# A change to a kernel

A Trainium2 kernel in raw Bass. Each change is traced through the code before it is run; then its result is given, and at the end why.

## The inputs

From the reference program:

~~~python
D_MODEL = 1024
BATCH = 1
SEQ = 256
DEPTH = 2
N_MIXERS = 2
N_A = (DEPTH + 1) // 2
N_B = DEPTH // 2
D_FF = 2816
LRU_WIDTH = D_MODEL
LRU_HEADS = 16
LRU_HEAD_DIM = LRU_WIDTH // LRU_HEADS
LRU_C = 8.0
CONV_WIDTH = 4
SG_WIDTH = D_MODEL
SG_HEADS = 8
SG_HEAD_DIM = SG_WIDTH // SG_HEADS
CHUNK = 128
NORM_EPS = 1e-6
N_META = 16
ATT_HEAD_DIM = 64
ATT_HEADS = D_MODEL // ATT_HEAD_DIM
ATT_KV_HEADS = ATT_HEADS // 8
ATT_WIDTH = ATT_HEADS * ATT_HEAD_DIM
ATT_KV_WIDTH = ATT_KV_HEADS * ATT_HEAD_DIM
WINDOW = 128
ATT_BLOCK = 128
ROT_DIM = ATT_HEAD_DIM // 4
ROPE_THETA = 500000.0
M_HEADS = 4
M_V_DIM = D_MODEL // M_HEADS
M_QK_DIM = M_V_DIM // 2
M_WIDTH = M_HEADS * M_V_DIM
M_QK_WIDTH = M_HEADS * M_QK_DIM
CHUNK_2 = 64
CONV_K = 4
MIX_WIDTH = ATT_WIDTH + M_WIDTH
SPLIT_SIZES = (ATT_WIDTH, ATT_KV_WIDTH, ATT_KV_WIDTH, ATT_WIDTH,
               M_QK_WIDTH, M_QK_WIDTH, M_WIDTH, M_HEADS, M_HEADS, M_WIDTH, M_WIDTH)
IN_WIDTH = sum(SPLIT_SIZES)
EPS = 1e-6
def setup_inputs(seed=0):
    out = dict(first_inputs(seed))
    for name, value in second_inputs(seed + 1).items():
        if name != "x":
            out[name + "_2"] = value
    return out
def setup_inputs(seed=0):
    import zlib
    import numpy as np
    out = dict(_drawn_inputs(seed))
    spreads = {}
    factors = {'rec_gate_a_b': 8.0,
     'rec_gate_x_b': 8.0,
     'sg_v_norm': 3.509,
     'norm_g_2': 8.0,
     'attn_q_norm_g_2': 8.0,
     'attn_k_norm_g_2': 8.0,
     'attn_sink_2': 8.0,
     'mlstm_conv_b_2': 46.096,
     'mlstm_b_i_2': 64.0,
     'mlstm_out_norm_g_2': 8.0}
    for name, (base, spread) in spreads.items():
        noise = np.random.default_rng([zlib.crc32(name.encode()), seed]).standard_normal(out[name].shape)
        drawn = base * np.exp(spread * noise) if base else spread * noise
        out[name] = __import__('jax').numpy.asarray(drawn.astype(out[name].dtype))
    for name, factor in factors.items():
        out[name] = (out[name] * factor).astype(out[name].dtype)
    return out
~~~

## The kernel

This version passes the check below. Parts that the changes do not touch are left out, as marked.

~~~python
import numpy as np
import concourse.bass as bass
from concourse import mybir
from contextlib import ExitStack
P = 128
D = 1024
NC8 = D // P
SEQ = 256
META = 16
L = META + SEQ
FF = 2816
NF = FF // P
DEPTH = 2
KU = 4
CU = 256
RING = 4
LEAD = 3
EPS = 1e-6
NEG = -1e30
BIG = 1e30
# ... lines 21 to 27 stand in the diff
TAIL = 16
FULL = 80
VZ = 5 * DH
NR = 2 * (NC8 + 1)
# ... lines 32 to 38 stand in the diff
    CONST_AT[_n] = _at
    _at += _w
CONST_ALL = _at
def constants():
    c = {n: np.zeros((P, w), np.float32) for n, w in CONST_W.items()}
    i = np.arange(P)
    c["ident"][i, i] = 1
    c["tri"][:] = i[:, None] <= i[None, :]
    def hidden(q, k):
        return ~((k <= q) & ((k < META) | (q - k < P)))
    c["amask"][:, :P] = NEG * hidden(i[:, None], i[None])
    c["amask"][:, P:] = NEG * hidden(P + i[:, None], np.arange(2 * P)[None])
# ... lines 51 to 60 stand in the diff
    for hd in range(ATT_H):
        r = hd % 2 * DH + hd % 8 // 2 * TAIL
        c["tail_head"][r:r + TAIL, hd] = 1
    inv = (500000.0 ** (-np.arange(0, ROT, 2, dtype=np.float32) / ROT)).astype(np.float32)
    ang = np.arange(L, dtype=np.float32)[None] * inv[:, None]
    c["cos"][:] = 1
# ... lines 67 to 80 stand in the diff
        PAR[_n] = (_t, _r, _k)
        _r += _k
EIGHT_TILES = ("rec_out", "sg_out")
PE_ADDS = ("rec_out",)
def plan():
    units, pairs, phases = [], [], {}
    def phase(name, src, layer, rows, cols):
        ub, pb = len(units), len(pairs)
# ... lines 89 to 95 left out
        both = [(p, kn) for p in range(len(cols)) for kn in ks]
        if name in EIGHT_TILES:
            both.sort(key=lambda b: b[1][0])
# ... lines 99 to 127 left out
    _, pb, npairs = PHASES[name]
# ... lines 129 to 189 left out
def build_stack(nc: bass.Bass, consts, x, ffn1_norm, ffn1_w_in, ffn1_w_out, mix_norm, ffn2_norm, ffn2_w_in, ffn2_w_out,
# ... lines 191 to 196 left out
    MUL, ADD, SUB, MAX, MIN = ALU.mult, ALU.add, ALU.subtract, ALU.max, ALU.min
# ... lines 198 to 201 left out
    with ExitStack() as ctx:
        def sb(name, shape, dt=fp32):
            return ctx.enter_context(nc.sbuf_tensor(name, shape, dt))
        def sem(name):
            return ctx.enter_context(nc.semaphore(name))
# ... lines 207 to 218 left out
        par_rows = sb("par_rows", [P, 2, P])
# ... lines 220 to 234 left out
        bank = [ctx.enter_context(nc.psum_tensor(f"bank{i}", [P, 512], fp32)) for i in range(8)]
        ffn_b = pre[:, :, 3:3 + SEQ]
        def cst(name, rows=P):
            return con[0:rows, CONST_AT[name]:CONST_AT[name] + CONST_W[name]]
        ident, tri = cst("ident"), cst("tri")
# ... lines 240 to 245 left out
        def pcol(name, k, rows=P):
            t, r, _ = PAR[name]
            return par[0:rows, t, r + k:r + k + 1]
        at = [0]
        def region(slots, width=L):
            o = at[0]
            at[0] += slots * width
            assert at[0] <= WORK_SLOTS * L, at[0]
            return work[:, o:o + slots * width].rearrange("p (c n) -> p c n", n=width)
# ... lines 255 to 261 left out
        ws_raw, ws_t, bs_all = region(NC8, P), region(NC8, P), region(NC8, P)
        at[0] = mixer_at
        sg_u, sg_v, sg_s = (region(NC8, SEQ) for _ in range(3))
        v_tok = region(2, D)
        sg_r = region(8, 2)
        at[0] = 0
        q = region(NC8)
        qk_at = at[0]
        qk = region(NC8)
        k_att, k_swap, v_att = region(1)[:, 0], region(1)[:, 0], region(1)[:, 0]
        mv = region(NC8)
        mvt = region(3, D)
        prob = region(2, AW)
        score = region(2, MW)
        norm_at = at[0]
        norms = region(4, NT * NR)
        pt = region(2, AW)
        own_at = at[0]
# ... lines 280 to 286 stand in the diff
        qsq = score[:, :, 0:L]
        qc, qs = pt[:, :, 0:L], prob[:, :, 0:L]
        r_t = region(1)[:, 0]
        att_s = region(12, 4)
        g_row = region(6)
# ... lines 292 to 297 stand in the diff
        pt_at = norm_at - MW
        def wide_qk(c, a):
            return work[:, qk_at + c * L + a:qk_at + c * L + a + FULL]
        def wide_pt(at_):
            return work[:, pt_at + at_:pt_at + at_ + FULL]
        n_sq = pt[:, :, 0:L]
        gate_x, gate_t = prob[:, :, 0:L], region(2)
        exp_b, m_b = gate_t[:, 0, :], gate_t[:, 1, :]
        g_x2 = cos_g
        sinks = sb("sinks", [P, DEPTH * ATT_H])
        sink_tail = sb("sink_tail", [P, 2 * DEPTH])
        neg_sinks = sb("neg_sinks", [P, DEPTH * ATT_H])
# ... lines 310 to 312 left out
        meta_t_x = k_att[:, 0:NC8 * META]
        xrow = work[:, 0:3 * D].rearrange("p (t n) -> p t n", n=D)
        orow = work[:, 0:2 * D].rearrange("p (t n) -> p t n", n=D)
        w_loaded = [sem(f"w_loaded{i}") for i in range(RING)]
        hi_made = sem("hi_made")
        lo_made = sem("lo_made")
        unit_done = sem("unit_done")
        first_done = sem("first_done")
        tile_read = sem("tile_read")
        act_hi = sem("act_hi")
        act_ready = sem("act_ready")
        act_new = sem("act_new")
        silu_done, gate_scaled, low_copied, halves_added = (
            sem(n) for n in ("silu_done", "gate_scaled", "low_copied", "halves_added"))
        meta_loaded, meta_t, meta_read, padded = (sem(n) for n in ("meta_loaded", "meta_t", "meta_read", "padded"))
        par_loaded, con_loaded, blk_loaded, sg_loaded, first_par = (
            sem(n) for n in ("par_loaded", "con_loaded", "blk_loaded", "sg_loaded", "first_par"))
        x_loaded = [sem(f"x_loaded{half}") for half in range(2)]
        ones_set, zero_set, cleared = sem("ones_set"), sem("zero_set"), sem("cleared")
        par_t, par_ready, xt_done, xt_read, xt_late, x_squared, h_squared, sq_added = (
            sem(n) for n in ("par_t", "par_ready", "xt_done", "xt_read", "xt_late", "x_squared", "h_squared", "sq_added"))
        sq_done, last_sq, sum_done, rms_done = sem("sq_done"), sem("last_sq"), sem("sum_done"), sem("rms_done")
        pool_ch, dch, ach = sem("pool_ch"), sem("dch"), sem("ach")
        meta_x, meta_hi, fin_sq, fin_sum, final_r, h_final = (
            sem(n) for n in ("meta_x", "meta_hi", "fin_sq", "fin_sum", "final_r", "h_final"))
        decay_e, decay_v = sem("decay_e"), sem("decay_v")
        conv_new, gates_mm, gates_sig, gated_in, ax_new, a2_new, mult2, mult_new = (
            sem(n) for n in ("conv_new", "gates_mm", "gates_sig", "gated_in", "ax_new", "a2_new", "mult2", "mult_new"))
        rec_gelu, rec_bx, scanned, conv_tap0, gate_one = (
            sem(n) for n in ("rec_gelu", "rec_bx", "scanned", "conv_tap0", "gate_one"))
# ... lines 343 to 350 stand in the diff
        kx_mm, kx_read, k_swapped = sem("kx_mm"), sem("kx_read"), sem("k_swapped")
        s_mm, s_max, s_exp, s_rec, s_prob0, s_prob = (
            sem(n) for n in ("s_mm", "s_max", "s_exp", "s_rec", "s_prob0", "s_prob"))
        s_tr, s_pt, s_pv, s_out = sem("s_tr"), sem("s_pt"), sem("s_pv"), sem("s_out")
        g_nx, g_e, g_cm, g_exp = sem("g_nx"), sem("g_e"), sem("g_cm"), sem("g_exp")
        tap0, conv2_new, qk_tanh, qk_new, mt_tr, mt_read = (
            sem(n) for n in ("tap0", "conv2_new", "qk_tanh", "qk_new", "mt_tr", "mt_read"))
        m_qk, m_arg_new, m_exp_new, m_pt_new = (
            sem(n) for n in ("m_qk", "m_arg_new", "m_exp_new", "m_pt_new"))
        m_num, m_sq, m_den, m_ms, ms_read = sem("m_num"), sem("m_sq"), sem("m_den"), sem("m_ms"), sem("ms_read")
        cum_loaded, floor_loaded, rows_stored = sem("cum_loaded"), sem("floor_loaded"), sem("rows_stored")
        gate_rows = nc.dram_tensor("gate_rows", (DEPTH, M_H, 2, L), fp32, kind="Internal").ap()
        m_dsq, m_root, m_sb, m_hm, m_taken = sem("m_dsq"), sem("m_root"), sem("m_sb"), sem("m_hm"), sem("m_taken")
        gate_act, ot_tr, stored = sem("gate_act"), sem("ot_tr"), sem("stored")
        ot_read = [sem(f"ot_read{g}") for g in range(4)]
# ... lines 366 to 388 left out
        def _(sp):
            t, r, k = PAR["ffn1_norm"]
            sp.dma_start(par_rows[r:r + k, t, :], ffn1_norm.rearrange("l (c p) -> (l c) p", p=P)).then_inc(first_par, 16)
            sp.dma_start(con[:, 0:P], consts[:, 0:P]).then_inc(con_loaded, 16)
            rows = dict(ffn1_norm=ffn1_norm, ffn2_norm=ffn2_norm, mix_norm=mix_norm,
# ... lines 394 to 402 left out
            def parameters():
                for n, src in srcs.items():
                    t, r, k = PAR[n]
                    sp.dma_start(par_rows[r:r + k, t, :], src).then_inc(par_loaded, 16)
                for n, src in (("attn_q_norm_g_2", attn_q_norm_g_2), ("attn_k_norm_g_2", attn_k_norm_g_2)):
# ... lines 408 to 413 stand in the diff
                    sp.wait_ge(lo_made, wait)
                sp.dma_start(raw[:, U % RING, 0:n, :], src).then_inc(w_loaded[U % RING], 16)
            small = [(ws_raw[:, :, :], sg_w_s[0].rearrange("h p q -> p h q")),
                     (bs_all[:, :, :], sg_b_s[0].rearrange("(o h) p -> o h p", o=1).broadcast_to((P, NC8, P))),
                     (sinks[:, :], attn_sink_2.rearrange("(o l) h -> o (l h)", o=1).broadcast_to((P, DEPTH * ATT_H)))]
            for g, src in enumerate((mlstm_b_i_2, mlstm_b_f_2)):
                small.append((gbias[:, g * DEPTH:(g + 1) * DEPTH], src.rearrange("l h -> h l")))
            for l in range(DEPTH):
                heads = attn_sink_2[l].rearrange("(g c e) -> g e c", g=2, e=2)
                for g in range(2):
                    for e in range(2):
                        src = heads[g, e].rearrange("(c o) -> c o", o=1).broadcast_to((4, TAIL))
                        dst = sink_tail[e * DH:(e + 1) * DH, 2 * l + g:2 * l + g + 1]
                        for c in range(4):
                            small.append((dst[c * TAIL:(c + 1) * TAIL, :], src[c:c + 1, :].rearrange("c t -> t c")))
            small.append((con[:, P:CONST_ALL], consts[:, P:CONST_ALL]))
            assert 16 * len(small) == SG_LOADS
            def straight(name, first=0):
                ub, pb, npairs = PHASES[name]
                for p in range(first, npairs):
                    for U in units_before(name, p):
                        src, l, k0, n, c0 = UNITS[U]
                        a = dram[src][l]
                        if name == "out01":
                            for dst, s_ in small[2 * (U - ub):2 * (U - ub) + 2]:
                                sp.dma_start(dst, s_).then_inc(sg_loaded, 16)
                        if name.startswith("mif"):
                            sp.wait_ge(lo_made, U - RING + 1)
# ... lines 442 to 448 left out
            def gate_up(name):
# ... lines 450 to 454 left out
                if ub == 0:
                    sp.dma_start(xrow[0:META, 2, :], meta_2).then_inc(meta_loaded, 16)
# ... lines 457 to 461 left out
            sp.wait_ge(zero_set, 1)
# ... lines 463 to 480 left out
            for g, (c0, n, ts) in enumerate(OUT_GROUPS):
                sp.wait_ge(ot_read[g], 1)
                for t in ts:
                    cols = slice(c0 * P, (c0 + n) * P)
                    sp.dma_start(out[0, t * P:(t + 1) * P, cols], orow[:, t, cols]).then_inc(stored, 16)
            sp.wait_ge(stored, 16 * 6)
# ... lines 487 to 494 left out
        def _(pe):
            mm = nc.tensor.matmul
# ... lines 497 to 502 left out
            def unit(U, k0, n, pair, npair_off, xs, N, first, last, ready, off, tiles=2, wide_x=False,
# ... lines 504 to 507 left out
                def bank_free(m):
                    T = 2 * pair + m
                    if T in BANK_OF:
# ... lines 511 to 513 left out
                        if BANK_OF[T] < 4:
                            pe.wait_ge(tile_read, T - 7)
                    elif T in FIRST_BANK and isinstance(off, int) and off == 0:
                        pe.wait_ge(tile_read, T - 7)
                    elif not isinstance(off, int):
                        pe.wait_ge(halves_added, TURNED[T] - 3 + tile_off(off))
                    elif not (T - 3 + off // 2 <= 0):
                        pe.wait_ge(tile_read, T - 3 + tile_off(off))
# ... lines 522 to 556 left out
            def norm_sum(n, T0):
                pe.wait_ge(sq_done, n)
                if n not in ACT_SQUARED:
                    mm(bank[4][:, T0:L], ones[:, :], sumsq[:, T0:L], start=True, stop=True).then_inc(sum_done, 1)
# ... lines 561 to 563 left out
                mm(bank[4][:, T0:L], ones[:, :], rms[:, T0:L], start=False, stop=True).then_inc(sum_done, 1)
# ... lines 565 to 601 left out
            nc.tensor.transpose(bank[0][:, 0:16], par_rows[0:16, 0, :], ident[0:16, 0:16]).then_inc(par_t, 1)
            pe.wait_ge(par_ready, 1)
            for c in range(NC8):
                if c % 4 == 0:
                    pe.wait_ge(x_loaded[c // 4], 32)
                for t in range(2):
                    i_ = nc.tensor.transpose(bank[c][:, t * P:(t + 1) * P], xrow[:, t, c * P:(c + 1) * P], ident)
# ... lines 609 to 611 left out
            def sum_of_x():
                pe.wait_ge(x_squared, 2)
                pe.wait_ge(xt_late, 4)
                for t in range(2):
                    i_ = mm(bank[4][:, META + t * P:META + (t + 1) * P], x_sums[:, t:t + 1].broadcast_to((P, P)), ident,
# ... lines 617 to 623 stand in the diff
                    i_ = nc.tensor.transpose(bank[6][:, c * META:(c + 1) * META], xrow[0:META, 2, c * P:(c + 1) * P],
                                             ident[0:META, 0:META])
                i_.then_inc(meta_t, 1)
                for t in range(2):
                    rows = sum(k for (tt, _, k) in PAR.values() if tt == t)
                    i_ = nc.tensor.transpose(bank[5][:, t * P:t * P + rows], par_rows[0:rows, t, :], ident[0:rows, 0:rows])
# ... lines 630 to 632 left out
            def gate_products(p):
                for c in (2 * p, 2 * p + 1):
# ... lines 635 to 637 left out
                    mm(bank[4 + c % 4][:, 0:SEQ], blocks_a[:, c, :], rec_x[:, c, :], start=True, stop=True)
                    mm(bank[4 + c % 4][:, SEQ:2 * SEQ], blocks_x[:, c, :], rec_x[:, c, :], start=True,
# ... lines 640 to 701 left out
            def rows_of(g, pb):
                c0, n, ts = OUT_GROUPS[g]
                pe.wait_ge(tile_read, 2 * pb + c0 + n)
# ... lines 705 to 709 left out
            k_pad = ((k_up[:, 0, :], k_swap), (k_up[:, 1, :], k_att))
            def v_pad(g, e, t):
                at_ = DH + 2 * DH * g - DH * e
                return va_z[:, t, at_:at_ + P]
            for l in range(DEPTH):
                I0 = len(ITEMS) * l
                def turn(c):
                    n = 9 * l + c
                    if c == 0:
# ... lines 719 to 721 left out
                        for t, (a, b) in enumerate(LT):
                            w = max(b - a, FULL)
                            mm(bank[4][0:w, 3 * NR + t:3 * NR + t + 1], rms_wide[:, a:a + w], ident[:, 0:1], start=True, stop=True)
                    pe.wait_ge(qsq_new, n + 1)
                    for t, (a, b) in enumerate(LT):
                        at = NR * t + 2 * c
# ... lines 728 to 741 stand in the diff
                        mm(bank[7][:, 0:L], cst("k_rows"), r_t, start=True, stop=True)
                        mm(bank[7][:, L:L + NR], cst("tail_rows"), norms[:, 3, 2 * NR:3 * NR], start=True,
                           stop=True).then_inc(rt_mm, 1)
                        return
                    pe.wait_ge(rs_new, l + 1)
                    for t, (a, b) in enumerate(LT):
                        i_ = tr(bank[4][0:NR, P + a:P + b], norms[0:b - a, 3, NR * t:NR * (t + 1)], ident[0:b - a, 0:b - a])
                    i_.then_inc(rt_mm, 1)
                def kx():
                    pe.wait_ge(q_ready, 9 * (l + 1))
                    for t, (a, b) in enumerate(LT):
                        tr(bank[5][0:b - a, t * P:(t + 1) * P], v_att[:, a:b], ident)
                    pe.wait_ge(g_exp, l + 1)
                    for t, (a, b) in enumerate(LT):
                        for w, r in enumerate((3,)):
                            at = 3 * P + 8 * t + 4 * w
                            i_ = tr(bank[5][0:b - a, at:at + 4], g_row[0:4, r, a:b], ident[0:4, 0:4])
                    i_.then_inc(kx_mm, 1)
                def att(v):
# ... lines 761 to 811 left out
                def mvt_chunk(c):
                    n = NC8 * l + c
                    pe.wait_ge(tile_read, 2 * PHASES[f"mv{l}"][1] + c + 1)
# ... lines 815 to 819 left out
                def ml(hd, stage):
# ... lines 821 to 833 left out
                    if stage == 1:
# ... lines 835 to 840 left out
                        for w in range(2):
                            for t, (a, b) in enumerate(LT):
                                at = (2 * hd + w) * P
                                mm(bank[6 + w][:, a:L], mvt[:, t, at:at + P], m_pt[:, MOFF[t]:MOFF[t] + L - a],
                                   start=t == 0, stop=t == 2)
                        for t, (a, b) in enumerate(LT):
                            i_ = mm(bank[4][:, a:L], ones[:, :], m_pt[:, MOFF[t]:MOFF[t] + L - a], start=t == 0, stop=t == 2)
                        i_.then_inc(m_num, 1)
                    if stage == 2:
                        pe.wait_ge(m_sq, n + 1)
# ... lines 851 to 857 stand in the diff
                    if l == 0 and u[0] == 1:
                        pe.wait_ge(fin_sum, 1)
                        mm(bank[5][:, 0:L], ones[:, :], fin_sum_t, start=True, stop=False)
                        pe.wait_ge(fin_sq, NC8)
                        mm(bank[5][:, 0:L], ones[:, :], mv[:, NC8 - 1, :], start=False, stop=False)
                        pe.wait_ge(sq_done, 6)
                        mm(bank[5][:, 0:L], epsc[:, 0:1].broadcast_to((P, P)), sumsq[:, 0:L], start=False,
                           stop=True).then_inc(sum_done, 1)
                        mm(bank[4][:, META:L], ones[:, :], sumsq[:, META:L], start=True, stop=True).then_inc(sum_done, 1)
# ... lines 867 to 869 left out
                    for kind, n in steps[early(steps):]:
                        do[kind](n)
                    u[0] += 1
                def early(steps):
                    return int([k for k, _ in steps[0:2]] == ["att", "att"])
# ... lines 875 to 897 left out
        def _(act):
# ... lines 899 to 934 left out
            def low_half(pr, m, i):
# ... lines 936 to 939 left out
                T = 2 * pr + m
                b = FIRST_BANK.get(T, T % 4) if isinstance(i, int) else T % 4
                nc.scalar.copy(ffn_b[:, m, :], bank[b][:, SEQ:2 * SEQ]).then_inc(low_copied, 1)
            def gate_turn(pb, ub, i, first=None):
# ... lines 944 to 955 left out
                for m in range(2):
                    act.wait_ge(tile_read, 2 * pb + m + 1 + o4)
# ... lines 958 to 962 left out
                for m in range(2):
                    act.wait_ge(tile_read, 2 * pb + 2 + m + 1 + o4)
                    if isinstance(i, int):
                        dst = xview(y_hi, 2 * i + m, SEQ)
                    else:
                        dst = y_hi[:, bass.ds(i * (2 * SEQ) + m * SEQ, SEQ)]
                        act.wait_ge(tile_read, 1)
                    nc.scalar.copy(dst, ffn_h[:, m, :]).then_inc(act_hi, 1)
# ... lines 971 to 975 left out
            def out_phase(name, g, N=SEQ, T0=META, before=None, sq=False, split=None, second=None):
                ub, pb, npairs = PHASES[name]
                for p in range(npairs):
# ... lines 979 to 988 left out
                    if name in PE_ADDS:
                        for m in range(2):
                            T = 2 * (pb + p) + m
# ... lines 992 to 995 left out
                            nc.scalar.copy(h[:, 2 * p + m, META:L], bank[BANK_OF[T]][:, 0:SEQ]).then_inc(tile_read, 1)
                    for m in range(2):
                        c = 2 * p + m
                        act.wait_ge(tile_read, 2 * (pb + p) + m + 1)
# ... lines 1000 to 1010 left out
            for half in range(2):
                cols = slice(half * 4 * P, (half + 1) * 4 * P)
                for t in range(2):
                    act.dma_start(xrow[:, t, cols], x[0, t * P:(t + 1) * P, cols]).then_inc(x_loaded[half], 16)
# ... lines 1015 to 1044 left out
            def taps0(p):
                for c in (2 * p, 2 * p + 1):
                    act.wait_ge(tile_read, 2 * pb + c + 1)
                    activation(rec_x[:, c, :], rec_p[:, c, 0:SEQ], ACT.Identity, scale=pcol("rec_conv_w", c),
                               bias=pcol("rec_conv_b", c)).then_inc(conv_tap0, 1)
# ... lines 1050 to 1077 left out
            def gelu(c, n):
                act.wait_ge(tile_read, 2 * (pb + 4) + c + n)
# ... lines 1080 to 1124 left out
            for p in range(4):
# ... lines 1126 to 1128 left out
                for m in range(2):
                    c = 2 * p + m
                    act.wait_ge(tile_read, 2 * pb + c + 1)
# ... lines 1132 to 1137 left out
            for p in range(4):
# ... lines 1139 to 1146 left out
                for m in range(2):
                    c = 2 * p + m
                    act.wait_ge(tile_read, 2 * pb + c + 1)
                    activation(sg_u[:, c, :], sg_u[:, c, :], ACT.Gelu_apprx_tanh).then_inc(sg_gelu, 1)
            out_phase("sg_out", lambda c: pcol("ffn2_norm", NC8 + c), before=lambda: upper2(range(6, 8)))
            in_phase("in12", 5)
            def final_split(c):
# ... lines 1154 to 1159 left out
                activation(mv[:, c, META:L], h[:, c, META:L], ACT.Square, scale=pcol("final_norm", c)).then_inc(fin_sq, 1)
            out_phase("out12", None, split=final_split)
            for l in range(DEPTH):
                I0 = len(ITEMS) * l
                T0 = META if l == DEPTH - 1 else 0
                def raw_tile(pr, m, dst, N):
                    act.wait_ge(tile_read, 2 * pr + m)
                    if m == 0:
                        act.wait_ge(first_done, FIRSTS[pr] + 1)
# ... lines 1169 to 1174 stand in the diff
                    act.wait_ge(tile_read, 2 * PHASES[f"kv{l}"][1] + 1 if c == 0 else 2 * PHASES[f"aq{l}"][1] + c)
                    if n >= 2:
                        act.wait_ge(turn_mm, n - 1)
                    if c == 0 and l:
                        act.wait_ge(m_hm, M_H * l)
                    activation(qsq[:, n % 2, :], src, ACT.Square).then_inc(qsq_new, 1)
# ... lines 1181 to 1186 left out
                def rt(step):
# ... lines 1188 to 1191 left out
                    act.wait_ge(q_ready, 9 * (l + 1))
# ... lines 1193 to 1198 left out
                def kx():
                    act.wait_ge(k_ready, l + 1)
                    act.wait_ge(padded, l + 2)
                    nc.scalar.copy(k_swap[DH:P, :], k_att[0:DH, :])
                    nc.scalar.copy(k_up[0:DH, 1, :], k_att[DH:P, :]).then_inc(k_swapped, 1)
                def att(v):
                    if 2 <= v <= len(ITEMS) + 1:
# ... lines 1206 to 1210 left out
                        dst = pt[:, v % 2, :]
# ... lines 1212 to 1237 left out
                def silu(c):
# ... lines 1239 to 1241 left out
                    activation(gate_t[:, c % 2, :], qk[:, c, :], ACT.Tanh, scale=0.5).then_inc(qk_tanh, 1)
# ... lines 1243 to 1288 left out
                do = dict(turn=turn, turned=nothing, rt=rt, kx=lambda n: kx(), att=att,
# ... lines 1290 to 1300 left out
                for ph in STREAM:
                    pb = PHASES[f"{ph}{l}"][1]
                    for p in range(PHASES[f"{ph}{l}"][2]):
                        for j, (U, _, _) in enumerate(units_of(pb + p)):
# ... lines 1305 to 1309 left out
                                steps = []
                            if later:
                                gate_chunks(*later)
                                later = None
                            if u == 1:
# ... lines 1315 to 1320 stand in the diff
                                activation(rms[:, 0:L], bank[5][:, 0:L], ACT.Sqrt, scale=1.0 / D,
                                           bias=eps_sq[:, 0:1]).then_inc(rms_done, 1)
                                act.wait_ge(sum_done, 8)
                                activation(sq[:, META:L], bank[4][:, META:L], ACT.Sqrt, scale=1.0 / D,
                                           bias=epsc[:, 0:1]).then_inc(rms_done, 1)
                            if u == 0 and l == 1:
                                root(8, 0)
                            if u == 3:
                                turn(0)
# ... lines 1330 to 1333 left out
                                cum_to_all(l, 0)
                                floor_to_all(l, 0)
                            if u == RS_AT:
                                roots()
                            if j == 1:
                                T = 2 * (pb + p)
# ... lines 1340 to 1345 stand in the diff
                                if ph == "mqk" and p == 0:
                                    act.wait_ge(g_cm, l + 1)
                                    activation(g_row[0:4, 5, :], g_row[0:4, 5, :], ACT.Exp, scale=-2.0).then_inc(g_exp, 1)
                                    act.wait_ge(g_exp, l + 1)
                                    act.dma_start(gate_rows[l], g_row[0:4, 4:6, :]).then_inc(rows_stored, 16)
                                if ph == "mqk":
                                    for m in range(2):
                                        c = 2 * p + m
                                        act.wait_ge(tile_read, T + m + 1)
                                        activation(qk[:, c, :], pre[:, m, 0:L], ACT.Identity,
                                                   scale=pcol("mlstm_conv_w_2", l * 4 * NC8 + c),
                                                   bias=pcol("mlstm_conv_b_2", l * NC8 + c)).then_inc(tap0, 1)
                                if ph == "mo":
                                    for m in range(2):
                                        act.wait_ge(tile_read, T + m + 1)
                                        activation(mv[:, 2 * p + m, T0:L], mv[:, 2 * p + m, T0:L], ACT.Tanh,
                                                   scale=0.5).then_inc(gate_act, 1)
                                if ph in ("ag", "mg"):
                                    for m in range(2):
                                        act.wait_ge(tile_read, T + m + 1)
# ... lines 1366 to 1378 left out
        def _(pool):
# ... lines 1380 to 1382 left out
            TT = nc.gpsimd.tensor_tensor
# ... lines 1384 to 1414 left out
            def h_squares(n, name, T0):
# ... lines 1416 to 1421 left out
                if name in EIGHT_TILES:
                    b = EIGHT_TILES.index(name)
                    for c in range(1, NC8):
# ... lines 1425 to 1428 left out
                        TT(sumsq[:, T0:L], part, squared[c % 2][:, T0:L], ADD).then_inc(
                            sq_added if c < NC8 - 1 else sq_done, 1)
                    return
                squares(lambda c: h[:, c, T0:L], lambda c: pool.wait_ge(tile_read, 2 * pb + c + 1), T0, sq_done,
                        NC8 - (n in ACT_SQUARED), gained_squares if n == 6 else None)
            def gate_scale(f):
                def turn(i):
# ... lines 1436 to 1464 left out
            pool.wait_ge(tile_read, 2 * PHASES["in12"][1])
# ... lines 1466 to 1480 left out
            for l in range(DEPTH):
                I0 = len(ITEMS) * l
                def att(v):
                    if 1 <= v <= len(ITEMS):
# ... lines 1485 to 1488 left out
                        TS = nc.gpsimd.tensor_scalar
                        pool.wait_ge(s_rec, n + 1)
                        if hd is None:
                            TS(pr[:, P:L], pr[:, P:L], rec[:, 0:1], None, MUL).then_inc(s_prob, 1)
                        else:
                            TS(pr[:, P:AW], pr[:, P:AW], rec[:, 1:2], None, MUL).then_inc(s_prob, 1)
                def turn(c):
                    n = 9 * l + c
                    src = k_att if c == 0 else q[:, c - 1, :]
                    pool.wait_ge(tile_read, 2 * PHASES[f"kv{l}"][1] + 1 if c == 0 else 2 * PHASES[f"aq{l}"][1] + c)
                    if c == 0:
                        pool.wait_ge(cos_ready, l + 1)
                        if l:
                            pool.wait_ge(m_hm, M_H * l)
# ... lines 1503 to 1509 stand in the diff
                        pool.wait_ge(rs_new, l + 1)
                        nc.gpsimd.memset(k_up[:, :, :], 0.0).then_inc(padded, 1)
                for u in range(STREAM_UNITS):
                    for kind, n in VISITS[u]:
                        if kind in ("att", "turn"):
                            dict(att=att, turn=turn)[kind](n)
                if l == 0:
                    pool.wait_ge(final_r, 1)
                    for c in range(NC8):
                        link(nc.gpsimd.tensor_scalar(h[:, c, META:L], h[:, c, META:L], pcol("final_norm", c), None, MUL))
# ... lines 1520 to 1523 left out
        def _(dve):
            V = nc.vector
            TT, TS, STT = V.tensor_tensor, V.tensor_scalar, V.scalar_tensor_tensor
# ... lines 1527 to 1562 left out
            def scaled(pr, m, dst, N, T0, off=0):
                wait_tile(pr, m, off)
                TT(dst, tile(pr, m, N), rstd[:, T0:L], MUL).then_inc(tile_read, 1)
            def gate_turn(pb, ub, i, f, count, first=None):
# ... lines 1567 to 1576 left out
                for m in range(2):
                    dve.wait_ge(low_copied, 44 * f + m + 1 + 4 * i)
                    TT(ffn_t[:, m, :], tile(pb, m, SEQ), ffn_b[:, m, :], ADD).then_inc(halves_added, 1)
                if halves:
                    inverse(first, META)
                for m in range(2):
                    dve.wait_ge(halves_added, 44 * f + m + 1 + 4 * i)
                    TT(ffn_t[:, m, :], ffn_t[:, m, :], rstd[:, META:L], MUL).then_inc(tile_read, 1)
                for U in range(ub + early, ub + 4):
                    split_w(U + LEAD, o)
                for m in range(2):
                    dve.wait_ge(low_copied, 44 * f + m + 3 + 4 * i)
                    T = 2 * (pb + 1) + m
                    up = bank[FIRST_BANK.get(T, T % 4) if isinstance(i, int) else T % 4]
                    TT(ffn_h[:, m, :], up[:, 0:SEQ], ffn_b[:, m, :], ADD).then_inc(halves_added, 1)
                for m in range(2):
                    dve.wait_ge(halves_added, 44 * f + m + 3 + 4 * i)
                    dve.wait_ge(gate_scaled, 22 * f + m + 1 + 2 * i)
                    TT(ffn_h[:, m, :], ffn_h[:, m, :], ffn_r[:, m, :], MUL).then_inc(tile_read, 1)
# ... lines 1596 to 1609 left out
            def out_phase(name, g, count, half=0.5, N=SEQ, T0=META, before=None, split=None, second=None):
                ub, pb, npairs = PHASES[name]
                for p in range(npairs):
# ... lines 1613 to 1619 left out
                    if name in EIGHT_TILES:
                        for m in range(2) if name not in PE_ADDS else ():
                            c = 2 * p + m
                            wait_tile(pb + p, m)
                            STT(out=h[:, c, T0:L], in0=tile(pb + p, m, N), scalar=half, in1=h[:, c, T0:L], op0=MUL,
                                op1=ADD).then_inc(tile_read, 1)
                        for m in range(2):
                            c = 2 * p + m
                            dve.wait_ge(tile_read, 2 * (pb + p) + m + 1)
                            split_x(x_lo, x_hi, c, N, h[:, c, T0:L], count + c, g(c))
                        continue
                    for m in range(2):
# ... lines 1632 to 1636 left out
                        STT(out=h[:, c, T0:L], in0=tile(pb + p, m, N), scalar=half, in1=h[:, c, T0:L], op0=MUL,
                            op1=ADD).then_inc(tile_read, 1)
# ... lines 1639 to 1686 left out
            def decays_of_lambda(unit):
# ... lines 1688 to 1693 left out
                if unit == 13:
# ... lines 1695 to 1700 left out
                    TS(decay[:, 3, :], decay[:, 9, :], 4.0, None, MUL).then_inc(decay_v, 1)
# ... lines 1702 to 1725 left out
            def scans(cs):
# ... lines 1727 to 1730 left out
                for c in cs:
                    dve.wait_ge(rec_bx, c + 1)
                    V.tensor_tensor_scan(rec_g[:, c, :], rec_a[:, c, :], rec_x[:, c, :], 0.0, MUL, ADD).then_inc(scanned, 1)
# ... lines 1734 to 1742 left out
            for p in range(8):
                for j, (U, _, _) in enumerate(units_of(pb + p)):
# ... lines 1745 to 1752 left out
                    if r in (2, 4):
                        dve.wait_ge(tile_read, 2 * pb + r)
# ... lines 1755 to 1764 left out
                    if j == 1:
# ... lines 1766 to 1768 left out
                        if p in (2, 3):
                            dve.wait_ge(tile_read, 2 * (pb + p) + 2)
# ... lines 1771 to 1799 left out
            for g in range(4):
                t, c0 = g // 2, 4 * (g % 2)
                dve.wait_ge(vt_tr, g + 1)
                TS(v_tok[:, t, c0 * P:(c0 + 4) * P], bank[5 + g % 3][:, :], sg_r[:, 1, t:t + 1], None, MUL).then_inc(vt_read, 1)
# ... lines 1804 to 1853 left out
            def rsqrt(y, x, t):
                i32 = mybir.dt.int32
                link(TS(y.bitcast(i32), x.bitcast(i32), 1, None, ALU.logical_shift_right))
                link(TS(y.bitcast(i32), y.bitcast(i32), -1, 0x5F3759DF, MUL, ADD))
                for _ in range(3):
                    link(TT(t, y, y, MUL))
                    link(STT(out=t, in0=t, scalar=-0.5, in1=x, op0=MUL, op1=MUL))
                    link(STT(out=y, in0=t, scalar=1.5, in1=y, op0=ADD, op1=MUL))
            for l in range(DEPTH):
                I0 = len(ITEMS) * l
                narrow = l == DEPTH - 1
                T0 = META if narrow else 0
                def tables():
                    gq, gk = pcol("attn_q_norm_g_2", l), pcol("attn_k_norm_g_2", l)
                    sc = DH ** -0.5
                    if l:
# ... lines 1870 to 1877 stand in the diff
                    if l:
                        dve.wait_ge(m_hm, M_H * l)
                    TT(g_row[0:4, 3, :], b0[0:4, 0:L], rstd[0:4, :], MUL)
                    link(TT(g_row[0:4, 0, :], b0[32:36, 0:L], rstd[32:36, :], MUL))
                    TS(g_row[0:4, 3, :], g_row[0:4, 3, :], gbias[:, l:l + 1], None, ADD)
                    link(TS(g_row[0:4, 0, :], g_row[0:4, 0, :], gbias[:, DEPTH + l:DEPTH + l + 1], None, ADD))
                    V.tensor_copy(g_row[0:1, 4, 0:1], g_row[0:1, 0, 0:1]).then_inc(tile_read, 2)
                    STT(out=g_row[0:4, 1, :], in0=g_row[0:4, 0, :], scalar=-1.0, in1=g_row[0:4, 0, :], op0=MUL,
                        op1=MIN).then_inc(g_nx, 1)
                def forget_rows(part):
# ... lines 1888 to 1894 left out
                    link(V.tensor_tensor_scan(g_row[0:4, 2, :], g_row[0:4, 0, :], g_row[0:4, 1, :], 0.0, MUL, ADD))
                    link(TT(g_row[0:4, 3, :], g_row[0:4, 3, :], g_row[0:4, 2, :], SUB))
                    link(V.tensor_tensor_scan(g_row[0:4, 4, :], g_row[0:4, 3, :], g_row[0:4, 3, :], 0.0, MAX, MAX))
                    link(TT(g_row[0:4, 5, :], g_row[0:4, 2, :], g_row[0:4, 4, :], ADD))
                    TS(g_row[0:4, 5, :], g_row[0:4, 5, :], M_MIN, None, MAX).then_inc(g_cm, 1)
                def rs():
                    dve.wait_ge(roots_new, l + 1)
                    link(V.reciprocal(norms[:, 3, :], norms[:, 0, :]))
                    TS(norms[:, 2, :], norms[:, 3, :], -1.0, None, MUL).then_inc(rs_new, 1)
                def token_eps():
                    at = 3 * NR
                    dve.wait_ge(turn_mm, 9 * (l + 1))
                    TS(eps_t[:, 0:2], bank[4][:, at:at + 2], EPS, None, MUL)
                    link(TS(eps_t[0:TAIL, 2:3], bank[4][0:TAIL, at + 2:at + 3], EPS, None, MUL))
                    TT(eps_t[:, 0:2], eps_t[:, 0:2], bank[4][:, at:at + 2], MUL)
                    TT(eps_t[0:TAIL, 2:3], eps_t[0:TAIL, 2:3], bank[4][0:TAIL, at + 2:at + 3], MUL).then_inc(eps_new, 1)
# ... lines 1911 to 1918 stand in the diff
                    link(TT(tail_t, bank[7][:, L + 2:L + NR], cst("tail_head"), MUL))
                    link(V.tensor_reduce(tail_r[:, 0:2], tail_t.rearrange("p (g n) -> p g n", g=2), mybir.AxisListType.X, ADD))
                    TS(tail_r[:, 2:4], tail_r[:, 0:2], -1.0, None, MUL)
                def kx():
                    dve.wait_ge(kx_mm, l + 1)
                    dve.wait_ge(padded, l + 2)
                    V.tensor_copy(k_up[0:DH, 0, :], k_att[0:DH, :])
                    for t, (a, b) in enumerate(LT):
                        i_ = V.tensor_copy(va_z[0:b - a, t, DH:VZ].rearrange("p (g n) -> p g n", n=P)[:, :, 0:DH],
                                           bank[5][0:b - a, t * P:(t + 1) * P].rearrange("p (g n) -> p g n", n=DH))
                    dve.wait_ge(k_swapped, l + 1)
                    link(i_)
                    V.memset(k_att[0:DH, :], 0.0)
                    V.tensor_copy(g_tok[:, 0:2, :], bank[5][:, 3 * P:3 * P + 16].rearrange("p (t n) -> p t n", n=8)[:, :, 0:4])
                    V.tensor_copy(g_tok[0:TAIL, 2, :], bank[5][0:TAIL, 3 * P + 16:3 * P + 20]).then_inc(kx_read, 1)
                def att(v):
                    if v < len(ITEMS):
# ... lines 1936 to 1942 left out
                        if hd is None:
                            link(V.tensor_tensor_reduce(s[:, 0:L], bank[4][:, 0:L], cst("tmask"), 1.0, NEG, ADD, MAX, mx[:, 0:1]))
                            TS(nm[:, 0:1], mx[:, 0:1], tail_r[:, 2 + g:3 + g], neg_tail[:, 2 * l + g:2 * l + g + 1], MUL, MIN).then_inc(s_max, 1)
# ... lines 1946 to 1955 left out
                    if v >= 3:
                        g, hd = ITEMS[v - 3]
                        n = I0 + v - 3
                        if hd is None:
                            dve.wait_ge(s_pv, n + 1)
                            V.tensor_copy(q[:, 4 * g:4 * g + 4, 2 * P:L],
                                          bank[7][:, 0:DH].rearrange("p (c t) -> p c t", t=TAIL)).then_inc(s_out, 1)
# ... lines 1963 to 1965 left out
                def silued(c):
                    dve.wait_ge(qk_tanh, NC8 * l + c + 1)
                    STT(out=qk[:, c, :], in0=gate_t[:, c % 2, :], scalar=1.0, in1=qk[:, c, :], op0=ADD, op1=MUL).then_inc(qk_new, 1)
                def att_later(v):
                    if v < len(ITEMS):
# ... lines 1971 to 1976 left out
                        TS(pr, pr, att_s[:, 8 + i, 0:1], None, MUL).then_inc(s_prob0, 1)
# ... lines 1978 to 2010 left out
                def ml_later(hd, stage):
# ... lines 2012 to 2027 left out
                    if stage == 2:
                        dve.wait_ge(m_ms, n + 1)
                        dve.wait_ge(m_den, n + 1)
                        STT(out=d_max, in0=d_max, scalar=256 * EPS, in1=bank[5][:, 0:L], op0=MUL, op1=ADD).then_inc(ms_read, 1)
# ... lines 2032 to 2084 left out
                do = dict(turn=nothing, turned=turn, rt=lambda n: rt() if n else None, kx=lambda n: kx(), att=att,
                          silu=nothing, silued=silued, mvt=nothing, ml=lambda hs: ml(*hs))
                do_later = dict(att=att_later, ml=lambda hs: ml_later(*hs))
                def tiles(ph, p, pr):
                    if ph == "kv":
                        dve.wait_ge(tile_read, 2 * pr + 1)
# ... lines 2091 to 2096 left out
                    if ph == "mqk":
                        dve.wait_ge(tile_read, 2 * pr)
# ... lines 2099 to 2218 left out
~~~

## The check

Each version is built for the chip and then run in the instruction-level simulator with its race detector on. The run must end, and the outputs must be finite and agree with the reference within bounds. A version can fail by a data race, a semaphore race, a deadlock, NaN or inf, wrong values, a read of memory that it has not written, or a refusal by the build. The simulator fills memory that was never written with NaN and refuses most reads of bytes that still belong to an earlier tile.

## Change 1, to the kernel above

~~~diff
--- before.py
+++ after.py
@@ -21,7 +21,7 @@
 ATT_H, DH, M_H, QK_D = 16, 64, 4, 128
 ROT = 16
 M_MIN = -41.0
-WORK_SLOTS = 65
+WORK_SLOTS = 67
 AW = 3 * P
 LT = [(0, 128), (128, 256), (256, 272)]
 NT = len(LT)
@@ -32,7 +32,7 @@
 MOFF = [0, L, L + (L - 128)]
 MW = MOFF[2] + 16
 C_AQ, C_KV, C_AG, C_MQK, C_MV, C_MIF, C_MO, C_MG = 0, 1024, 1280, 2304, 3328, 4352, 4360, 5384
-CONST_W = dict(ident=P, tri=P, amask=AW, tmask=L, mmask=P, rot=P, head_mean=2, cos=L, sin=L, k_rows=P, tail_rows=P, tail_head=ATT_H)
+CONST_W = dict(ident=P, tri=P, amask=AW, tmask=L, mmask=P, head_mean=2, cos=L, sin=L, k_rows=P, tail_rows=P, tail_head=ATT_H)
 CONST_AT = {}
 _at = 0
 for _n, _w in CONST_W.items():
@@ -51,10 +51,6 @@
     c["tmask"][:] = NEG * hidden(2 * P + i[:, None] % TAIL, np.arange(L)[None])
     c["mmask"][:] = BIG * (i[None] < i[:, None])
     half = ROT // 2
-    for h0 in (0, DH):
-        for d in range(half):
-            c["rot"][h0 + half + d, h0 + d] = -1
-            c["rot"][h0 + d, h0 + half + d] = 1
     c["head_mean"][i, i // DH] = 1.0 / DH
     c["k_rows"][i // DH, i] = 1
     c["tail_rows"][i % TAIL, i] = 1
@@ -67,14 +63,14 @@
     for h0 in (0, DH):
         for k in (0, half):
             c["cos"][h0 + k:h0 + k + half] = np.cos(ang)
-            c["sin"][h0 + k:h0 + k + half] = np.sin(ang)
+            c["sin"][h0 + k:h0 + k + half] = np.sin(ang) * (1 if k else -1)
     return np.concatenate([c[n] for n in CONST_W], 1)
 PAR = {}
 for _t, _rows in enumerate([
     [("ffn1_norm", 16), ("ffn2_norm", 16), ("mix_norm", 16), ("final_norm", 8), ("rec_conv_w", 32), ("rec_conv_b", 8),
      ("rec_gate_a_b", 8), ("rec_gate_x_b", 8), ("rec_lambda", 8), ("sg_v_norm", 8)],
     [("norm_g_2", 16), ("mlstm_conv_w_2", 64), ("mlstm_conv_b_2", 16), ("mlstm_out_norm_g_2", 16),
-     ("attn_q_norm_g_2", 2), ("attn_k_norm_g_2", 2)],
+     ("attn_q_norm_g_2", 2), ("attn_k_norm_g_2", 2), ("attn_q_crossed", 2), ("attn_k_crossed", 2)],
 ]):
     _r = 0
     for _n, _k in _rows:
@@ -280,7 +276,7 @@
         va_z = region(3, VZ)
         q_tail = region(2, P)
         cos_g = region(2)
-        rot_g = region(2, P)
+        sin_g = region(2)
         tail_r = region(1, 4)[:, 0]
         tail_t = region(1, ATT_H)[:, 0]
         eps_t = region(1, 4)[:, 0]
@@ -292,6 +288,7 @@
         g_tok = region(3, 4)
         s_b = work[:, own_at:own_at + L]
         cum_row, floor_row = g_row[:, 0, :], g_row[:, 1, :]
+        crossed_k, crossed_q = qk[:, NC8 - 1, :], mv
         d_max, d_root = (work[:, own_at + k * L:own_at + (k + 1) * L] for k in (1, 2))
         k_up = cos_g
         m_arg, m_pt = score[:, 0, :], score[:, 1, :]
@@ -343,8 +340,9 @@
         sg_gelu, sg_sqs, sg_sum, sg_rms = sem("sg_gelu"), sem("sg_sqs"), sem("sg_sum"), sem("sg_rms")
         ws_tr, ws_read, vt_tr, vt_read, sg_mm, sg_read = (
             sem(n) for n in ("ws_tr", "ws_read", "vt_tr", "vt_read", "sg_mm", "sg_read"))
-        cos_ready, qsq_new, qc_new, turn_mm, rot_mm, q_ready = (
-            sem(n) for n in ("cos_ready", "qsq_new", "qc_new", "turn_mm", "rot_mm", "q_ready"))
+        cos_ready, qsq_new, qc_new, turn_mm, q_ready = (
+            sem(n) for n in ("cos_ready", "qsq_new", "qc_new", "turn_mm", "q_ready"))
+        crossed = [sem(f"crossed{i}") for i in range(5)]
         rs_new, rt_mm, rt_read, k_ready, tail_new = (
             sem(n) for n in ("rs_new", "rt_mm", "rt_read", "k_ready", "tail_new"))
         eps_new, roots_new = sem("eps_new"), sem("roots_new")
@@ -408,6 +406,13 @@
                     t, r, k = PAR[n]
                     for e in range(2):
                         sp.dma_start(par_rows[r:r + k, t, e * DH:(e + 1) * DH], src).then_inc(par_loaded, 16)
+                half = ROT // 2
+                for n, src in (("attn_q_crossed", attn_q_norm_g_2), ("attn_k_crossed", attn_k_norm_g_2)):
+                    t, r, k = PAR[n]
+                    both = par_rows[r:r + k, t, :].rearrange("l (e d) -> l e d", e=2)
+                    for a, b, w in ((0, half, half), (half, 0, half), (ROT, ROT, DH - ROT)):
+                        g = src[:, b:b + w].rearrange("l (o d) -> l o d", o=1).broadcast_to((k, 2, w))
+                        sp.dma_start(both[:, :, a:a + w], g).then_inc(par_loaded, 16)
             def load(U, src, wait):
                 n = UNITS[U][3]
                 if wait is not None:
@@ -617,7 +622,7 @@
                             start=True, stop=True)
                 i_.then_inc(sum_done, 1)
             def parameters():
-                pe.wait_ge(par_loaded, 16 * 17)
+                pe.wait_ge(par_loaded, 16 * 23)
                 pe.wait_ge(xt_late, 4)
                 pe.wait_ge(meta_loaded, 16)
                 for c in range(NC8):
@@ -728,14 +733,6 @@
                         w = max(b - a, FULL)
                         i_ = mm(bank[4][0:w, at:at + 2], score[:, n % 2, a:a + w], cst("head_mean"), start=True, stop=True)
                     i_.then_inc(turn_mm, 1)
-                def turned(c):
-                    n = 9 * l + c
-                    pe.wait_ge(qc_new, n + 1)
-                    pe.wait_ge(cos_ready, l + 1)
-                    if c >= 2:
-                        pe.wait_ge(q_ready, n - 1)
-                    mm(bank[5 + n % 2][:, 0:L], rot_g[:, 0 if c else 1, :], qs[:, n % 2, :], start=True,
-                       stop=True).then_inc(rot_mm, 1)
                 def rt(step):
                     if step:
                         pe.wait_ge(rt_read, l + 1)
@@ -851,7 +848,7 @@
                         for w in range(2):
                             i_ = mm(bank[5][:, 0:L], ones[:, :], n_sq[:, w, :], start=w == 0, stop=w == 1)
                         i_.then_inc(m_ms, 1)
-                do = dict(turn=turn, turned=turned, rt=rt, kx=lambda n: kx(), att=att,
+                do = dict(turn=turn, turned=lambda n: None, rt=rt, kx=lambda n: kx(), att=att,
                           silu=lambda n: None, silued=lambda n: None, mvt=mvt_chunk, ml=lambda hs: ml(*hs))
                 u = [0]
                 def visits(j):
@@ -1169,6 +1166,12 @@
                     else:
                         act.wait_ge(unit_done, units_of(pr)[-1][0] + 1)
                     nc.scalar.copy(dst, bank[(2 * pr + m) % 4][:, 0:N]).then_inc(tile_read, 1)
+                def cross(i, src, dst, landed):
+                    half = ROT // 2
+                    act.wait_ge(tile_read, landed)
+                    for a in (0, DH):
+                        for x, y in ((a, a + half), (a + half, a)):
+                            act.dma_start(dst[x:x + half], src[y:y + half]).then_inc(crossed[i], 16)
                 def turn(c):
                     n = 9 * l + c
                     src = k_att if c == 0 else q[:, c - 1, :]
@@ -1315,6 +1318,7 @@
                                 if l:
                                     act.wait_ge(m_hm, M_H * l)
                                 raw_tile(pb, 0, k_att, L)
+                                cross(4, k_att, crossed_k, 2 * pb + 1)
                             if u == 1 and l == 0:
                                 root_table()
                                 act.wait_ge(sum_done, 7)
@@ -1340,6 +1344,7 @@
                                 if ph == "aq":
                                     for m in range(2):
                                         raw_tile(pb + p, m, q[:, 2 * p + m, T0:L], L - T0)
+                                    cross(p, q[:, 2 * p:2 * p + 2, T0:L], crossed_q[:, 2 * p:2 * p + 2, T0:L], T + 2)
                                 if ph == "mif":
                                     act.wait_ge(g_nx, l + 1)
                                     activation(g_row[0:4, 2, :], g_row[0:4, 1, :], ACT.Exp).then_inc(g_e, 1)
@@ -1503,7 +1508,8 @@
                         nc.gpsimd.memset(va_z[:, :, :], 0.0)
                     if n >= 2:
                         pool.wait_ge(q_ready, n - 1)
-                    TT(qs[:, n % 2, :], src, cst("sin"), MUL)
+                    pool.wait_ge(crossed[(c - 1) // 2 if c else 4], 64 * (l + 1))
+                    TT(qs[:, n % 2, :], crossed_q[:, c - 1, :] if c else crossed_k, sin_g[:, 0 if c else 1, :], MUL)
                     TT(qc[:, n % 2, :], src, cos_g[:, 0 if c else 1, :], MUL).then_inc(qc_new, 1)
                     if c == NC8:
                         pool.wait_ge(qc_new, n + 1)
@@ -1870,8 +1876,8 @@
                         dve.wait_ge(m_hm, M_H * l)
                     TS(cos_g[:, 0, :], cst("cos"), gq, sc, MUL, MUL)
                     TS(cos_g[:, 1, :], cst("cos"), gk, None, MUL)
-                    TS(rot_g[:, 0, :], cst("rot"), gq, sc, MUL, MUL)
-                    TS(rot_g[:, 1, :], cst("rot"), gk, None, MUL).then_inc(cos_ready, 1)
+                    TS(sin_g[:, 0, :], cst("sin"), pcol("attn_q_crossed", l), sc, MUL, MUL)
+                    TS(sin_g[:, 1, :], cst("sin"), pcol("attn_k_crossed", l), None, MUL).then_inc(cos_ready, 1)
                 def gates_in(pr):
                     wait_tile(pr, 1)
                     b0 = bank[(2 * pr) % 4]
@@ -1911,8 +1917,8 @@
                 def turn(c):
                     n = 9 * l + c
                     dst = k_att if c == 0 else q[:, c - 1, :]
-                    dve.wait_ge(rot_mm, n + 1)
-                    TT(dst, bank[5 + n % 2][:, 0:L], qc[:, n % 2, :], ADD).then_inc(q_ready, 1)
+                    dve.wait_ge(qc_new, n + 1)
+                    TT(dst, qs[:, n % 2, :], qc[:, n % 2, :], ADD).then_inc(q_ready, 1)
                 def rt():
                     dve.wait_ge(rt_mm, 2 * l + 2)
                     TT(k_att, k_att, bank[7][:, 0:L], MUL).then_inc(k_ready, 1)
~~~

### Trace

1. The hunks in order.
- `WORK_SLOTS` goes 65 to 67. `rot` leaves the constants (128 columns). `sin` gets a sign per half.
- `PAR` gains two names of two rows each.
- `rot_g` (2×128) becomes `sin_g` (2×272). `crossed_k` is `qk[:, 7, :]` and `crossed_q` is `mv`.
- Semaphore `rot_mm` goes and `crossed[0..4]` come. SP gets six DMAs, and `par_loaded` is awaited at 16*23.
- PE loses `turned` (banks 5 and 6). ACT gains `cross` DMAs.
- Pool waits for `crossed` and multiplies the crossed rows. DVE builds `sin_g`, waits for `qc_new` and adds `qs` and `qc`.

2. Is the space enough? Work grows by 2*272 - 2*128 = 288 columns, against 2*272 = 544 added. The constants shrink by 128 columns, so SBUF grows by (544 - 128)*4 = 1664 bytes per partition. The total cannot be formed. `s_b`, `d_max` and `d_root` need 816 columns from `own_at`. `va_z` there has 3*320 = 960, so those aliases stay off `sin_g`.

3. Is the count of 23 right? Table 0 has ten names, with `ffn1_norm` on `first_par`; four of the old table 1 names are plain. That gives 13, plus 2*2 for the two attention gains: 17. The new loop issues 2*3 = 6, giving 23. Rows of table 1 become 116 + 4 = 120, which fits both the 128-row tile and the transpose. How `srcs` is built is left out. Its old count of 13 leaves no room for other names.

4. Is the algebra the same? The old product gave out[d] = -g[d+8]·sin·x[d+8] and out[d+8] = g[d]·sin·x[d]. The DMAs put src 8:16 in dst 0:8 and src 0:8 in dst 8:16, at bases 0 and 64. The crossed gain takes g[8:16], then g[0:8]. `(1 if k else -1)` gives minus for rows 0:8. The factor `sc` is on the q table only, as before. The values agree.

5. Do the unmoved partitions hold NaN? The DMAs fill rows 0:16 and 64:80 only, and `TT` reads 128 rows, where zero times NaN is NaN. `final_split` writes `mv[:, c, META:L]` on all partitions before layer 0. PE reads all of `mv[:, NC8 - 1, :]`. Columns 0:16 of the other tiles, and `qk[:, 7]`, rest on lines that are left out, though the mixers use work widely. No printed line shows a hole.

6. Semaphore values. Each `cross` issues four DMAs of 16, so 64 per layer, and Pool waits for 64*(l+1), the full total. The Trainium skill's DMA page says only the full count means all has landed. Layer 1's `cross(4)` follows `act.wait_ge(m_hm, M_H * l)`, so layer 0's counts have been consumed. `cross` waits for `2 * pb + 1`, the first kv tile, and `T + 2`, both aq tiles, on ACT's own copies. No cycle appears: Pool waits on DMAs that ACT issues with no dependence on Pool's turn.

7. Are `qs` and `qc` reused safely? At n = 2 Pool waits for `q_ready` 1, which is DVE's add of turn 0. At n = 8 it waits for 7, the add of turn 6. `qc_new` rides on the second Pool instruction. Its completion covers all eight cores, and each core runs its own shares in order, so the earlier `qs` is done too. The two operands of the add start at partition 0.

8. Do later writers of `mv` or `qk[:, 7]` overtake Pool's read? ACT's `mqk` writes `qk[:, c, :]` after `tile_read`. ACT's `rt` and PE's `kx` wait for `q_ready` at 9*(l+1), which follows every Pool read. `VISITS` and the stream order are left out, so whether those visits precede the writes cannot be read off.

9. Which waits went with PE's `turned`? It waited for `qc_new`, `cos_ready` and `q_ready`, and DVE waited for `rot_mm`. DVE overwrites `dst`, that is `k_att` or `q[:, c - 1, :]`. Its readers before that are ACT's Square into `qsq`, Pool's `qc` product and now the DMAs. The DMAs are covered by `crossed`, then `qc_new`.

10. What orders the Square before DVE's overwrite? Formerly PE ran `turn(c)`, with `pe.wait_ge(qsq_new, n + 1)`, ahead of `turned(c)`. The later matmul's `rot_mm` therefore implied the Square had ended. Now DVE waits only for `qc_new`. Pool's turn waits for `tile_read`, `cos_ready`, `m_hm`, `q_ready` and `crossed`, none of which the Square raises.

11. Trip c = 0, layer 0: ACT copies `k_att` and issues `cross(4)` at u = 1, but its Square comes at `if u == 3: turn(0)`. Pool may finish `qc_new` = 1 from the DMA alone. DVE may then write `k_att` while ACT's Square is unstarted. At c = 1, `cross(0)` follows the aq copy and Pool again needs nothing from the Square. At c = 8, Pool's `q_ready` 7 is the add of turn 6, not Square 8. ACT's `turn_mm` wait orders older squares, not this one.

12. Could another chain close it? DVE's weight splits may wait for `unit_done` of a PE unit that follows PE's `turn(c)`; with LEAD 3 and RING 4 this would hold if the `turned` visit is late enough. `split_w` and `VISITS` are left out, so that closure is unproven.

13. Weighing: arithmetic, counts and buffers close. The ordering of ACT's Square against DVE's in-place add lost its printed chain, with less certain hazards in the reuse of `mv`. The forecast is a data race on `k_att` or `q`, moderated by a possible indirect order through the weight ring.

Verdict before the run: it fails with a data race (chance of passing: 45 in 100).

### Result

The version passed the check.

## Why change 1 passed

A near version failed with a semaphore race:

~~~text
SemaphoreRace: Activation (I-10273) increments semaphore 180:crossed from 64 to 80 and is not ordered after Pool (I-11970)'s wait for it >= 64, which can be met by Activation (I-10238) (incremented it to 16), Activation (I-10239) (incremented it to 32), Activation (I-10240) (incremented it to 48), Activation (I-10241) (incremented it to 64) and also by Activation (I-10239) (incremented it to 32), Activation (I-10240) (incremented it to 48), Activation (I-10241) (incremented it to 64) and this update: on hardware the wait may pass after either.
~~~

From that version to this one:

~~~diff
--- before.py
+++ after.py
@@ -341,6 +341,7 @@
         ws_tr, ws_read, vt_tr, vt_read, sg_mm, sg_read = (
             sem(n) for n in ("ws_tr", "ws_read", "vt_tr", "vt_read", "sg_mm", "sg_read"))
-        cos_ready, qsq_new, qc_new, turn_mm, crossed, q_ready = (
-            sem(n) for n in ("cos_ready", "qsq_new", "qc_new", "turn_mm", "crossed", "q_ready"))
+        cos_ready, qsq_new, qc_new, turn_mm, q_ready = (
+            sem(n) for n in ("cos_ready", "qsq_new", "qc_new", "turn_mm", "q_ready"))
+        crossed = [sem(f"crossed{i}") for i in range(5)]
         rs_new, rt_mm, rt_read, k_ready, tail_new = (
             sem(n) for n in ("rs_new", "rt_mm", "rt_read", "k_ready", "tail_new"))
@@ -1166,10 +1167,10 @@
                         act.wait_ge(unit_done, units_of(pr)[-1][0] + 1)
                     nc.scalar.copy(dst, bank[(2 * pr + m) % 4][:, 0:N]).then_inc(tile_read, 1)
-                def cross(src, dst, landed):
+                def cross(i, src, dst, landed):
                     half = ROT // 2
                     act.wait_ge(tile_read, landed)
                     for a in (0, DH):
                         for x, y in ((a, a + half), (a + half, a)):
-                            act.dma_start(dst[x:x + half], src[y:y + half]).then_inc(crossed, 16)
+                            act.dma_start(dst[x:x + half], src[y:y + half]).then_inc(crossed[i], 16)
                 def turn(c):
                     n = 9 * l + c
@@ -1318,5 +1319,5 @@
                                     act.wait_ge(m_hm, M_H * l)
                                 raw_tile(pb, 0, k_att, L)
-                                cross(k_att, crossed_k, 2 * pb + 1)
+                                cross(4, k_att, crossed_k, 2 * pb + 1)
                             if u == 1 and l == 0:
                                 root_table()
@@ -1344,5 +1345,5 @@
                                     for m in range(2):
                                         raw_tile(pb + p, m, q[:, 2 * p + m, T0:L], L - T0)
-                                    cross(q[:, 2 * p:2 * p + 2, T0:L], crossed_q[:, 2 * p:2 * p + 2, T0:L], T + 2)
+                                    cross(p, q[:, 2 * p:2 * p + 2, T0:L], crossed_q[:, 2 * p:2 * p + 2, T0:L], T + 2)
                                 if ph == "mif":
                                     act.wait_ge(g_nx, l + 1)
@@ -1508,5 +1509,5 @@
                     if n >= 2:
                         pool.wait_ge(q_ready, n - 1)
-                    pool.wait_ge(crossed, 64 * (5 * l + (2 + (c - 1) // 2 if c else 1)))
+                    pool.wait_ge(crossed[(c - 1) // 2 if c else 4], 64 * (l + 1))
                     TT(qs[:, n % 2, :], crossed_q[:, c - 1, :] if c else crossed_k, sin_g[:, 0 if c else 1, :], MUL)
                     TT(qc[:, n % 2, :], src, cos_g[:, 0 if c else 1, :], MUL).then_inc(qc_new, 1)
~~~

The easiest break was the count on which Pool takes the crossed rows. `cross` issues four DMAs of 16 for `k_att` and four for each of four pairs of `q` tiles, and ACT does not wait for one group to land before issuing the next.

In the near version all five groups raised one `crossed`, and Pool's first wait was for 64. The message names the case: I-10238 to I-10241 take it to 64 and I-10273 takes it to 80. Three of the first four plus I-10273 also make 64, so Pool could have read `crossed_k` before one slice had landed. The message supplies the rule that such a wait races. The Trainium skill's page on DMA supplies the hardware side: completion is not FIFO per issuing engine, and DMAs in flight on one semaphore can fill each other's count.

Here `crossed[i]` receives exactly four DMAs per layer, and `64 * (l + 1)` needs all of them. Layer 1 cannot add early: `act.wait_ge(m_hm, M_H * l)` precedes its first `cross`, and ACT's `act.wait_ge(q_ready, 9 * (l + 1))` in layer 0 follows every DVE add, hence every Pool wait.

The Square before DVE's in-place add also stayed ordered; the chain is likely a later compute increment of ACT that DVE awaits.

The trace in hindsight. Step 11 went wrong, and with it the forecast in step 13; step 10 reads the printed waits of DVE's and Pool's `turn` correctly. Step 11 says "DVE may then write `k_att` while ACT's Square is unstarted". It assumed that Pool's waits are the only link from ACT to DVE, and that DVE reaches its add as soon as `qc_new` allows. The printed code keeps `turn` and `turned` as separate visits, and `do = dict(turn=nothing, turned=turn, ...` puts DVE's add in `turned`, which `VISITS`, left out here, presumably places later. PE still runs `turn` with its `qsq_new` wait between stream units, and on ACT `turn(0)` at `u == 3` stands before the `aq` copies in a `j == 1` block that raise `tile_read`. Those are possible routes for an order that does not need `rot_mm`. Step 12 named one such route, yet step 13 still ranked the race first.

Step 6 reached the right counts and the `m_hm` order, but never said what the five semaphores are for, which is the risk the near version met. The sums in steps 2, 3 and 7 hold on recount.

To carry over. When several groups of DMAs that may be in flight together feed waits on partial totals, check that every increment a wait does not count comes after that wait or after the increments it counts; a semaphore for each group makes this easier. When a removed instruction carried an order, look for a surviving chain through the other engines' visits before calling a race.
